# A change to a kernel

A Trainium2 kernel in raw Bass. Each change is traced through the code before it is run; then its result is given, and at the end why.

## The inputs

From the reference program:

~~~python
D_MODEL = 1024
BATCH = 1
SEQ = 256
DEPTH = 2
N_HEADS_A = 8
HEAD_DIM_A = 64
KV_LATENT = 256
IDX_HEADS = 8
IDX_DIM = 64
TOPK_MAX = 256
Q_BLOCK = 128
SSM_D_INNER = 1024
SSM_HEADS = 16
SSM_HEAD_DIM = SSM_D_INNER // SSM_HEADS
SSM_GROUPS = 2
SSM_STATE = 128
SSM_CONV = 4
SSM_CHUNK = 128
SC_WIDTH = D_MODEL
SC_CONV = 3
D_FF = -(-8 * D_MODEL // (3 * 256)) * 256
EPS = 1e-6
A_SIZES = (N_HEADS_A * HEAD_DIM_A, KV_LATENT, IDX_HEADS * IDX_DIM, IDX_DIM, IDX_HEADS)
B_SIZES = (SSM_D_INNER, SSM_D_INNER + 2 * SSM_GROUPS * SSM_STATE, SSM_HEADS)
D_IN_EVEN = sum(A_SIZES) + sum(B_SIZES)
D_OUT_EVEN = N_HEADS_A * HEAD_DIM_A + SSM_D_INNER
DEPTH_2 = 1
HEAD_DIM = 64
FOX_HEADS = 8
SWA_HEADS = 8
SWA_KV_HEADS = 2
SWA_GROUP = SWA_HEADS // SWA_KV_HEADS
WINDOW = 128
ROPE_THETA = 10000.0
N_GROUPS = 8
EXPERTS_PER_GROUP = 8
N_EXPERTS = N_GROUPS * EXPERTS_PER_GROUP
TOP_K = 2
D_EXPERT = D_MODEL // 2
MOE_BLOCK = 128
FOX_W = FOX_HEADS * HEAD_DIM
N_IN = sum(IN_SPLITS)
def setup_inputs(seed=0):
    out = dict(first_inputs(seed))
    for name, value in second_inputs(seed + 1).items():
        if name != "x":
            out[name + "_2"] = value
    return out
def setup_inputs(seed=0):
    import zlib
    import numpy as np
    out = dict(_drawn_inputs(seed))
    spreads = {}
    factors = {'l0_kv_norm': 5.283,
     'l1_ffn_norm': 3.944,
     'b_gate_2': 8.0,
     'attn_sinks_2': 5.156,
     'b_group_2': 8.0,
     'b_expert_2': 7.894,
     'l0_conv_b': 2.671,
     'l0_ssm_norm': 3.369}
    for name, (base, spread) in spreads.items():
        noise = np.random.default_rng([zlib.crc32(name.encode()), seed]).standard_normal(out[name].shape)
        drawn = base * np.exp(spread * noise) if base else spread * noise
        out[name] = __import__('jax').numpy.asarray(drawn.astype(out[name].dtype))
    for name, factor in factors.items():
        out[name] = (out[name] * factor).astype(out[name].dtype)
    return out
~~~

## The kernel

This version passes the check below. Parts that the changes do not touch are left out, as marked.

~~~python
from contextlib import ExitStack
import numpy as np
import concourse.bass as bass
from concourse import mybir
F32 = mybir.dt.float32
F32R = mybir.dt.float32r
I32 = mybir.dt.int32
ALU = mybir.AluOpType
ACT = mybir.ActivationFunctionType
AX_X = mybir.AxisListType.X
P = 128
T = 256
NT = T // P
D = 1024
KD = D // P
# ... lines 16 to 27 left out
D_FF = 2816
NF = D_FF // P
N_GROUPS = 8
PER_GROUP = 8
N_EXPERTS = 64
D_EXPERT = 512
NE = D_EXPERT // P
CAP = 128
SLOTS = 6
# ... lines 37 to 42 stand in the diff
ARENA = 18176
STAT = 1056
LOG1P = [1 / (2 * k + 1) for k in range(8, 0, -1)]
UNITS = [(0, 0, (0, 2, 4, 6), P), (0, 4, (1, 3, 5, 7), P),
         (1, 8, (0, 2), T), (1, 10, (1, 3), T), (1, 12, (4, 6), T), (1, 14, (5, 7), T)]
# ... lines 48 to 60 left out
class PsumOrder:
    def __init__(self, tile_ready, act_drained, dve_drained):
        self.tile_ready = tile_ready
        self.sem = {"act": act_drained, "dve": dve_drained}
        self.at, self.info, self.count = {}, [], {"act": 0, "dve": 0}
        self.n = 0
    def add(self, name, drainer):
        assert name not in self.at, name
        self.at[name] = len(self.info)
        self.n += 1
        self.count[drainer] += 1
        self.info.append((name, drainer, self.n, self.count[drainer]))
    def skip(self):
        self.info.append(None)
    def bank(self, name):
        return self.at[name] % 8
    def ready(self, name):
        return self.tile_ready, self.info[self.at[name]][2]
    def drained(self, name):
        _, drainer, _, k = self.info[self.at[name]]
        return self.sem[drainer], k
    def bank_free(self, name):
        before = self.at[name] - 8
        if before < 0 or self.info[before] is None:
            return None
        return self.drained(self.info[before][0])
class WeightRing:
    def __init__(self, landed):
        self.landed_sem = landed
        self.next = 0
        self.dmas = [0] * SLOTS
        self.last = [None] * SLOTS
        self.unit = {}
    def add(self, name, n_dma, release, slot=None):
        if slot is None:
            slot, self.next = self.next % SLOTS, self.next + 1
        before = self.last[slot]
        self.dmas[slot] += n_dma
        self.unit[name] = (slot, before, 16 * self.dmas[slot])
        self.last[slot] = release
        return slot
    def slot(self, name):
        return self.unit[name][0]
    def landed(self, name):
        slot, _, value = self.unit[name]
# ... lines 106 to 111 stand in the diff
    def __call__(self, ins):
        self.base = self.base + 1
        ins.then_inc(self.sem, 1)
        self.eng.wait_ge(self.sem, self.base)
def program(nc, d, out):
    with ExitStack() as ctx:
        def sb(name, shape, dt=F32):
            return ctx.enter_context(nc.sbuf_tensor(name, shape, dt))
        def sem(name):
            return ctx.enter_context(nc.semaphore(name))
# ... lines 122 to 125 left out
        xn = sb("xn", [P, NT, D])
# ... lines 127 to 129 left out
        with ExitStack() as float32_names:
            ring, xnT, arena = [float32_names.enter_context(nc.sbuf_tensor(name, shape, F32)) for name, shape in (
                ("ring", [P, SLOTS, SLOT]), ("xnT", [P, KD, T]), ("arena", [P, ARENA]))]
        ring_r = [sb(f"ring_r{i}", [P, SLOT], F32R) for i in range(SLOTS)]
        xnT_r, arena_r = sb("xnT_r", [P, KD, T], F32R), sb("arena_r", [P, ARENA], F32R)
# ... lines 135 to 143 left out
        arena_at, stat_at = [0], [0]
        def carve(*shape, of=arena):
            v = part(of, arena_at[0], shape)
            arena_at[0] += int(np.prod(shape))
            return v
# ... lines 149 to 152 left out
        def c(name, a=None, b=None):
            at, width = AT[name]
            a, b = (0, width) if a is None else (a, a + 1 if b is None else b)
            return small[:, at + a:at + b]
# ... lines 157 to 161 left out
        ss, mean, rstd = few(8, NT), few(8, NT), few(8, NT)
# ... lines 163 to 168 left out
        mixT = carve(12, T)
# ... lines 170 to 183 left out
        iw, dt_in, dt, a_dt = few(NT, 8), few(NT, 16), few(NT, 16), few(NT, 16)
        neg_A = few(16)
        acs, acs_exp, end_exp = few(3, 16), few(16), few(16)
        top8 = few(NT, 8)
        sp = few(7, NT * 16)
# ... lines 189 to 199 stand in the diff
        fox_d = carve(2, 512)
        gates = carve(2, KD, T)
        mergedT = xn[:, :, :].rearrange("p a b -> p (a b)").rearrange("p (k t) -> p k t", k=KD)
        stat_mark = stat_at[0]
        stat_at[0] = 240
# ... lines 205 to 209 left out
        arena_at[0] = 0
# ... lines 211 to 230 left out
        psum = ctx.enter_context(nc.psum_tensor("psum", [P, 8, 512], F32))
        small_in, x_in, row_in, router_in = sem("small_in"), sem("x_in"), sem("row_in"), sem("router_in")
        landed = [sem(f"landed{i}") for i in range(SLOTS)]
        tile_ready, act_drained, dve_drained = sem("tile_ready"), sem("act_drained"), sem("dve_drained")
        act_step, dve_step, pool_step = sem("act_step"), sem("dve_step"), sem("pool_step")
        squares, rstd_ready, xn_ready = sem("squares"), sem("rstd_ready"), sem("xn_ready")
        part_used = sem("part_used")
        kv_sq, kv_rstd, ckv_ready = sem("kv_sq"), sem("kv_rstd"), sem("ckv_ready")
        pads_zero = sem("pads_zero")
        logits_masked, probs_raw, sums_inverted, probs_ready = (
            sem("logits_masked"), sem("probs_raw"), sem("sums_inverted"), sem("probs_ready"))
        conv_sum, conv_done = sem("conv_sum"), sem("conv_done")
        il_used, ssm_y, end_sub = sem("il_used"), sem("ssm_y"), sem("end_sub")
        sp_abs, sp_exp, a_ready, a_log_exp = sem("sp_abs"), sem("sp_exp"), sem("a_ready"), sem("a_log_exp")
        xdt_ready, decays_ready = sem("xdt_ready"), sem("decays_ready")
        seg_ready, seg_exp, ssm_w = sem("seg_ready"), sem("seg_exp"), sem("ssm_w")
        state_ready, y_sq, y_rstd, y_ready = sem("state_ready"), sem("y_sq"), sem("y_rstd"), sem("y_ready")
        f_abs, f_exp, log_f_ready = sem("f_abs"), sem("f_exp"), sem("log_f_ready")
        angles, sincos, roped = sem("angles"), sem("sincos"), sem("roped")
# ... lines 250 to 255 stand in the diff
        x_rows, m_sel, m_xg, m_xg_hi, m_xg_lo = sem("x_rows"), sem("m_sel"), sem("m_xg"), sem("m_xg_hi"), sem("m_xg_lo")
        m_small, m_selT, m_gate = sem("m_small"), sem("m_selT"), sem("m_gate")
        m_hi, m_lo, m_unit, m_silu, m_h = sem("m_hi"), sem("m_lo"), sem("m_unit"), sem("m_silu"), sem("m_h")
        m_turned, m_hT_hi, m_hT_lo = sem("m_turned"), sem("m_hT_hi"), sem("m_hT_lo")
# ... lines 260 to 269 stand in the diff
                    before(u)
                    O.add(f"{kind}_l{u}", "dve")
                if 1 <= u <= len(UNITS):
                    O.add(f"{kind}_t{u - 1}", "act")
                if u >= 2:
                    O.add(f"{kind}_o{u - 2}", "dve")
        def plan_out(name):
            for tc, h in RES:
# ... lines 278 to 352 left out
        W = WeightRing(landed)
        for n, last in (("iq", "iq1"), ("misc", "misc1"), ("q", "q1"), ("xb0", "xb1"), ("xb1", "xb3"), ("xb2", "xb5"),
                        ("z0", "z10"), ("z1", "z11")):
            W.add(n, 1, O.ready(last))
        W.add("kv", 2, O.ready("v1"))
        parts = [0]
        def part_release():
            parts[0] += 1
            return part_used, parts[0]
        def plan_rows(name, n, tiles):
# ... lines 363 to 380 stand in the diff
            W.add(n, 1, O.ready(last))
        plan_rows("out2", 2, "out2")
        MOE = []
        for e in range(PER_GROUP):
            MOE += [("w1", e), ("w3", e)] + ([("w2", e - 1)] if e else [])
        MOE.append(("w2", PER_GROUP - 1))
        assert len(MOE) == 3 * PER_GROUP and len(MOE) % SLOTS == 0
        MOE_SLOT = [(W.next + u) % SLOTS for u in range(len(MOE))]
# ... lines 389 to 392 left out
        def slot8(s, n=512):
            return ring[:, s, 0:KD * n].rearrange("p (k n) -> p k n", k=KD)
        def bank(name):
            return psum[:, O.bank(name), :]
# ... lines 397 to 402 stand in the diff
            cc, hq = i // 4, i % 4
            return O.ready(f"y{cc}{hq // 2}") if hq % 2 else (ssm_y, 2 * cc + hq // 2 + 1)
        NORMS = {0: 0, 1: 1, 2: 2, 3: 3, "first": 4, 4: 5, 5: 6, "last": 7}
        GAIN = ["attn_norm", "ffn_norm", "l1_norm", "ffn1_norm", "attn2_norm", "moe_norm"]
# ... lines 407 to 409 left out
        def hi_lo_passes(x_hi, x_lo, u_hi, u_lo):
            return ((x_hi, u_hi), (x_hi, u_lo), (x_lo, u_hi))
        PREFETCH = MOE[:SLOTS]
        @block.sync
        def _(sp):
# ... lines 415 to 418 left out
            def load(name, *pieces):
                if W.vacated(name):
                    sp.wait_ge(*W.vacated(name))
                for dst, src in pieces:
                    sp.dma_start(dst, src).then_inc(landed[W.slot(name)], 16)
# ... lines 424 to 428 left out
            def ffn(n, gate, up, down):
# ... lines 430 to 476 left out
            def expert_load(kind, e, u):
                slot = MOE_SLOT[u]
                if kind == "w2":
                    dst, src = unit_rows_at(slot), d["w2"][bass.ds(e * NE, NE)].rearrange("k p n -> p k n")
                else:
                    dst, src = ring[:, slot, :], d[kind][bass.ds(e, 1)].rearrange("a p n -> p (a n)")
# ... lines 483 to 516 left out
        def _(pe):
            mm = nc.tensor.matmul
            seen = [0]
            def begin(name):
                if O.bank_free(name):
                    pe.wait_ge(*O.bank_free(name))
            def end(name, ins):
                seen[0] += 1
                assert O.ready(name)[1] == seen[0], name
                ins.then_inc(tile_ready, 1)
            def norm_T(n):
                pe.wait_ge(xn_ready, NT * (n + 1))
                for j in range(4):
                    name = f"norm{n}_{j}"
                    begin(name)
                    for kk in range(2):
                        for tc in range(NT):
                            at = kk * T + tc * P
# ... lines 535 to 541 stand in the diff
                begin(name)
                for m in range(count):
                    for k in range(KD):
                        last = mm(bank(name)[:, m * T:(m + 1) * T], w[:, k, (first + m) * P:(first + m + 1) * P],
                                  xnT[:, k, :], start=(k == 0), stop=(k == KD - 1))
                end(name, last)
            def tokens(name, unit, tc, width, n=512):
                w = slot8(W.slot(unit), n)
# ... lines 550 to 554 left out
            def out_rows(name, src, n):
                for tc, h in RES:
                    begin(f"{name}_{tc}{h}")
                for kc in range(4 * n):
                    unit = f"{name}w{kc // 4}"
                    if kc % 4 == 0:
                        pe.wait_ge(*W.landed(unit))
                    for tc, h in RES:
                        last = mm(bank(f"{name}_{tc}{h}"), src[:, kc, tc * P:(tc + 1) * P],
                                  unit_rows(unit)[:, kc % 4, h * 512:(h + 1) * 512],
# ... lines 565 to 570 stand in the diff
                K = KINDS[kind] * NU
                def logits(u):
                    tc, _, heads, w = UNITS[u]
                    name = f"{kind}_l{u}"
                    begin(name)
                    for i, h in enumerate(heads):
# ... lines 577 to 588 left out
                def mix(u):
                    tc, _, heads, w = UNITS[u]
                    name = f"{kind}_o{u}"
                    pe.wait_ge(*O.drained(f"{kind}_t{u}"))
# ... lines 593 to 609 left out
            def ffn(n):
                norm_T(2 * n + 1)
                normed(2 * n + 1)
                base = O.at[f"ffn{n}_11"] + 1
                gu = [psum[:, (base + b) % 8, :] for b in range(2)]
# ... lines 615 to 648 stand in the diff
                pe.wait_ge(ffn_h, (n + 1) * NF)
                down(NF - 1, s[(NF - 1) % FFN_RING], stop=True)
            pe.wait_ge(small_in, 32)
            norm_T(0)
            normed(0)
            pe.wait_ge(*W.landed("iq"))
            for j in range(2):
                channels(f"iq{j}", "iq", 2 * j)
            pe.wait_ge(*W.landed("misc"))
# ... lines 658 to 666 left out
            for name in ("iq0", "iq1", "ik"):
                pe.wait_ge(*O.drained(name))
# ... lines 669 to 676 left out
            pe.wait_ge(*W.landed("q"))
# ... lines 678 to 768 left out
            pe.wait_ge(*O.drained("B_tok"))
# ... lines 770 to 784 left out
            for j in range(4):
                name = f"yT{j}"
                begin(name)
                for kk in range(2):
                    for tc in range(NT):
                        at = kk * T + tc * P
                        last = nc.tensor.transpose(bank(name)[:, at:at + P],
                                                   y_tok[:, tc, (2 * j + kk) * P:(2 * j + kk + 1) * P], ident)
                end(name, last)
            for j in (2, 3):
                pe.wait_ge(*O.drained(f"yT{j}"))
            out_rows("out0", mixT, 3)
            ffn(0)
# ... lines 798 to 817 stand in the diff
            for n in ("fq", "fk"):
                pe.wait_ge(*W.landed(n))
                for j in range(2):
                    channels(f"{n}{j}", n, 2 * j)
            pe.wait_ge(*W.landed("fv"))
            for tc in range(NT):
                tokens(f"fv{tc}", "fv", tc, 512)
            pe.wait_ge(*W.landed("misc2"))
            for tc in range(NT):
                tokens(f"misc2_{tc}", "misc2", tc, 264, 264)
            pe.wait_ge(*W.landed("sq"))
            for tc in range(NT):
                tokens(f"sq{tc}", "sq", tc, 512)
            for n in ("gf", "gs"):
                for j in range(4):
                    if j % 2 == 0:
                        pe.wait_ge(*W.landed(f"{n}{j // 2}"))
# ... lines 835 to 840 left out
            def forget_sums(u):
                tc, _, heads, wd = UNITS[u]
# ... lines 843 to 914 left out
            def expert_in(u, n):
                kind, e = MOE[u]
                pe.wait_ge(m_lo, n * NM + (u + 1))
                dst = psum[:, (H1_BANK if kind == "w1" else H3_BANK)[e % 2], :]
                u_hi, u_lo = w_hi[:, u % HI_SLOTS, :], ring_r[MOE_SLOT[u]]
# ... lines 920 to 925 left out
            def expert_out(u, n, halfway=lambda: None):
# ... lines 927 to 929 left out
                u_hi, u_lo = w_hi[:, u % HI_SLOTS, :], ring_r[MOE_SLOT[u]]
# ... lines 931 to 940 left out
            def gather(n):
                pe.wait_ge(m_sel, n + 1)
                for k in range(KD):
                    dst = psum[:, XG_BANK[k // 4], (k % 4) * CAP:(k % 4 + 1) * CAP]
# ... lines 945 to 988 left out
        def _(act):
            A = nc.scalar.activation
            def square(n, source):
                for tc in range(NT):
                    act.wait_ge(*source(tc))
                    A(xn[:, tc, :], x[:, tc, :], ACT.Square, accum_out=ss[:, NORMS[n], tc:tc + 1]).then_inc(squares, 1)
            def added(name):
                return lambda tc: O.drained(f"{name}_{tc}1")
            def norm_T(n):
                for j in (0, 2):
                    act.wait_ge(*O.ready(f"norm{n}_{j}"))
                    for kk in range(2):
# ... lines 1001 to 1006 stand in the diff
                if len(dst.shape) == 3:
                    src = src.rearrange("p (a b) -> p a b", a=dst.shape[1])
                A(dst, src, func).then_inc(act_drained, 1)
            def attention(kind):
                K = KINDS[kind]
                def probs(u):
# ... lines 1013 to 1015 left out
                    if u >= 2:
                        act.wait_ge(*O.ready(f"{kind}_t{u - 2}"))
# ... lines 1018 to 1022 left out
                    if kind == "swa":
                        act.wait_ge(sink_sub, u + 1)
                        A(sink_e[:, at:at + nh], sink_d[:, at:at + nh], ACT.Exp).then_inc(sink_exp, 1)
                for u in range(NU + 1):
                    if u < NU:
                        probs(u)
# ... lines 1029 to 1040 stand in the diff
            act.wait_ge(*O.ready("iq0"))
            copy("iq0", iqT[:, 0:2, :])
            copy("ik", ikT, T)
            for tc in range(NT):
                act.wait_ge(*O.drained(f"misc{tc}"))
                A(work[:, tc, :], ckv[:, tc, :], ACT.Square, accum_out=ss_kv[:, tc, :]).then_inc(kv_sq, 1)
# ... lines 1047 to 1053 left out
            A(sp[:, 1, :], sp[:, 0, :], ACT.Exp, scale=-1.0).then_inc(sp_exp, 1)
            A(neg_A, c("A_log"), ACT.Exp).then_inc(a_log_exp, 1)
# ... lines 1056 to 1062 left out
            for j in range(6):
                if j >= 2:
                    act.wait_ge(conv_sum, j - 1)
                act.wait_ge(*O.ready(f"xb{j}"))
                A(xp[:, j % 2, :, 3:259], bank2(f"xb{j}"), ACT.Copy).then_inc(act_drained, 1)
# ... lines 1068 to 1087 left out
            A(end_exp, sp[:, 2, 0:16], ACT.Exp).then_inc(decays_ready, 1)
            A(acs_exp, acs[:, 1, :], ACT.Exp).then_inc(decays_ready, 1)
            def seg(i):
                act.wait_ge(*O.drained(f"bc{i // 4}{i % 4}"))
                if i >= 2:
                    act.wait_ge(ssm_w, i - 1)
                A(pr[:, i % 2, :], lm[:, i % 2, :], ACT.Exp).then_inc(seg_exp, 1)
# ... lines 1095 to 1100 left out
            for i in range(4):
                cc, g = i // 2, i % 2
                act.wait_ge(y_gated, i + 1)
                A(xs[:, cc, g * 512:(g + 1) * 512], y_tok[:, cc, g * 512:(g + 1) * 512], ACT.Square,
                  accum_out=ssg[:, cc, g:g + 1]).then_inc(y_sq, 1)
            for j in (0, 2):
                act.wait_ge(*O.ready(f"yT{j}"))
                for kk in range(2):
# ... lines 1109 to 1119 stand in the diff
            norm_T(4)
            copy("fq0", qT[:, 0:2, :])
            copy("fk0", kT[:, 0:2, :])
            for tc in range(NT):
                copy(f"fv{tc}", v_tok[:, tc, :])
            for tc in range(NT):
                act.wait_ge(*O.ready(f"misc2_{tc}"))
                A(f_in[:, tc, :], bank(f"misc2_{tc}")[:, 0:8], ACT.Copy)
                A(rope_x[:, tc, 512:640], bank(f"misc2_{tc}")[:, 8:136], ACT.Copy)
                A(sv[:, tc, :], bank(f"misc2_{tc}")[:, 136:264], ACT.Copy).then_inc(act_drained, 1)
            act.wait_ge(f_abs, 1)
            A(f_u, f_tmp[:, 0, :], ACT.Exp, scale=-1.0).then_inc(f_exp, 1)
# ... lines 1132 to 1134 left out
            A(sin_t[:, :, :], red[:, :, :], ACT.Sin).then_inc(sincos, 1)
            A(cos_t[:, :, :], cosr[:, :, :], ACT.Sin).then_inc(sincos, 1)
            for gi, n in enumerate(("gf", "gs")):
                for j in range(4):
                    act.wait_ge(*O.ready(f"{n}{j}"))
# ... lines 1140 to 1175 left out
            with act.Fori(0, passes) as p:
# ... lines 1177 to 1179 left out
                with act.Fori(0, N_GROUPS) as g:
                    n = act.snap(p * N_GROUPS + g)
                    for u, (kind, e) in enumerate(MOE):
# ... lines 1183 to 1192 left out
                        if kind == "w1":
                            act.wait_ge(m_unit, n * NM + (u + 1))
                            A(h_e[:, e % 2, :], psum[:, H1_BANK[e % 2], :], ACT.Silu).then_inc(m_silu, 1)
# ... lines 1196 to 1200 left out
                    for i in range(2):
                        A(y_hi[:, i * 512:(i + 1) * 512], psum[:, Y_BANK[i], :], ACT.Copy).then_inc(m_y_hi, 1)
# ... lines 1203 to 1207 left out
        def _(dve):
            V = nc.vector
            step = Steps(dve, dve_step)
            def drain(name, ins):
                ins.then_inc(dve_drained, 1)
                dve.wait_ge(*O.drained(name))
            def norm(n):
                for tc in range(NT):
                    dve.wait_ge(rstd_ready, NT * NORMS[n] + tc + 1)
                    V.tensor_scalar(xn[:, tc, :], x[:, tc, :], rstd[:, NORMS[n], tc:tc + 1], None,
                                    ALU.mult).then_inc(xn_ready, 1)
                for j in (1, 3):
                    dve.wait_ge(*O.ready(f"norm{n}_{j}"))
                    for kk in range(2):
                        k = 2 * j + kk
# ... lines 1223 to 1228 stand in the diff
                    dve.wait_ge(rstd_ready, NT * NORMS[n] + tc + 1)
                    V.scalar_tensor_tensor(x[:, tc, :], x[:, tc, :], rstd[:, NORMS[n], tc:tc + 1], norm_row[:, :],
                                           ALU.mult, ALU.mult).then_inc(done, 1)
                    dve.wait_ge(done, tc + 1)
            def add_out(name):
                for tc, h in RES:
                    tile = f"{name}_{tc}{h}"
                    dve.wait_ge(*O.ready(tile))
                    part_x = x[:, tc, h * 512:(h + 1) * 512]
                    drain(tile, V.tensor_tensor(part_x, part_x, bank(tile), ALU.add))
            def copy(name, dst):
                dve.wait_ge(*O.ready(name))
# ... lines 1241 to 1243 left out
                drain(name, V.tensor_copy(dst, src))
# ... lines 1245 to 1255 left out
            def attention(kind, mask_of, dst):
                K = KINDS[kind]
                def masked(u):
# ... lines 1259 to 1272 left out
                    dve.wait_ge(*O.ready(name))
                    dst_l = lm[:, u % 2, :].rearrange("p (a b) -> p a b", a=nh)
                    drain(name, V.scalar_tensor_tensor(dst_l, bank(name).rearrange("p (a b) -> p a b", a=nh), DH ** -0.5,
# ... lines 1276 to 1281 left out
                    if kind == "swa":
                        V.tensor_tensor(sink_d[:, col:col + nh], sinks, m, ALU.subtract).then_inc(sink_sub, 1)
# ... lines 1284 to 1292 left out
                def mixed(u):
                    tc, _, heads, w = UNITS[u]
                    nh, a = len(heads), DH * (heads[0] % 2)
                    name = f"{kind}_o{u}"
                    dve.wait_ge(*O.ready(name))
                    out_u = dst[a:a + DH, heads[0] // 2:heads[0] // 2 + nh, tc * P:(tc + 1) * P]
                    src = bank(name)[a:a + DH, 0:nh * P].rearrange("p (a b) -> p a b", a=nh)
                    drain(name, V.tensor_copy(out_u, src))
                for u in range(NU + 2):
                    if u < NU:
                        masked(u)
                    if 1 <= u <= NU:
                        invert(u - 1)
# ... lines 1306 to 1319 stand in the diff
            copy("iq1", iqT[:, 2:4, :])
            for tc in range(NT):
                name = f"misc{tc}"
                dve.wait_ge(*O.ready(name))
                step(V.tensor_scalar(iw[:, tc, :], bank(name)[:, 256:264], DH ** -0.5 * HEADS ** -0.5, None, ALU.mult))
                step(V.tensor_tensor(dt_in[:, tc, :], bank(name)[:, 264:280], c("dt_bias"), ALU.add))
                drain(name, V.tensor_copy(ckv[:, tc, :], bank(name)[:, 0:256]))
# ... lines 1327 to 1332 left out
            for u, (tc, _, heads, w) in enumerate(UNITS):
                dve.wait_ge(*O.drained(f"il{u}"))
# ... lines 1335 to 1390 left out
            def gather(cc, g):
# ... lines 1392 to 1395 left out
                drain(f"y{cc}{g}", V.tensor_tensor(y, bank(f"y{cc}{g}"), xs[:, cc, cols], ALU.add))
                if cc == 1:
                    dve.wait_ge(*O.ready(f"yo{g}"))
                    t = y_part[:, 0, :]
                    dve.wait_ge(decays_ready, 2)
                    drain(f"yo{g}", V.tensor_tensor(t.rearrange("p (a b) -> p a b", a=8),
# ... lines 1402 to 1422 left out
            for j in (1, 3):
                dve.wait_ge(*O.ready(f"yT{j}"))
                for kk in range(2):
                    k = 2 * j + kk
# ... lines 1427 to 1439 stand in the diff
                step(V.tensor_scalar(sc_conv[:, b, :], cv[:, b, 2:T + 2], c("sc_w", 2 * KD + j), None, ALU.mult))
                for tap in (1, 0):
# ... lines 1442 to 1450 stand in the diff
            for tc in range(NT):
                step(V.tensor_scalar(ang[:, tc, :], c("freq"), pos_f[:, tc:tc + 1], None, ALU.mult))
            step(V.tensor_scalar(rope_k[:, :, :], ang[:, :, :], 1 / (2 * np.pi), ROUND, ALU.mult, ALU.add))
            step(V.tensor_scalar(rope_k[:, :, :], rope_k[:, :, :], ROUND, None, ALU.subtract))
# ... lines 1455 to 1461 left out
            dve.wait_ge(*O.drained("misc2_1"))
# ... lines 1463 to 1471 left out
            dve.wait_ge(*O.ready("fox_c"))
            drain("fox_c", V.tensor_copy(fox_c[:, :, :], bank("fox_c")[:, 0:16].rearrange("p (a b) -> p a b", a=NT)))
            attention("fox", lambda tc: causal_mask[tc], mixT[:, 0:4, :])
            attention("swa", lambda tc: window_mask[tc], mixT[:, 4:8, :])
            for j in range(4):
                for gi, n in enumerate(("pf", "ps")):
                    dve.wait_ge(*O.ready(f"{n}{j}"))
                    drain(f"{n}{j}", V.tensor_tensor(lm[:, gi, :].rearrange("p (a b) -> p a b", a=2), bank2(f"{n}{j}"),
# ... lines 1480 to 1599 left out
        def _(pool):
# ... lines 1601 to 1605 left out
            def norm(n):
                for tc in range(NT):
                    r = NORMS[n]
                    pool.wait_ge(squares, NT * r + tc + 1)
                    inverse_root(ss[:, r, tc:tc + 1], mean[:, r, tc:tc + 1], rstd[:, r, tc:tc + 1], D, rstd_ready)
# ... lines 1611 to 1687 left out
def layout(i):
# ... lines 1689 to 1694 left out
    q, kk = np.arange(P)[:, None], np.arange(P)[None, :]
# ... lines 1696 to 1715 left out
    for name, (at, width) in AT.items():
# ... lines 1717 to 1754 left out
~~~

## The check

Each version is built for the chip and then run in the instruction-level simulator with its race detector on. The run must end, and the outputs must be finite and agree with the reference within bounds. A version can fail by a data race, a semaphore race, a deadlock, NaN or inf, wrong values, a read of memory that it has not written, or a refusal by the build. The simulator fills memory that was never written with NaN and refuses most reads of bytes that still belong to an earlier tile.

## Change 1, to the kernel above

~~~diff
--- before.py
+++ after.py
@@ -37,6 +37,7 @@
 SLOT = 4096
 HI_SLOTS = 3
 FFN_RING = 4
+FFN_WORDS = 3072
 PI = 3.1415925
 TWO_PI = (6.28125, 0.0019350051879882812, 3.019915981956753e-07)
 ROUND = 12582912.0
@@ -106,6 +107,25 @@
         return self.landed_sem[slot], value
     def vacated(self, name):
         return self.unit[name][1]
+class SplitOrder:
+    def __init__(self, high, low):
+        self.high_sem, self.low_sem = high, low
+        self.unit = {}
+    def add(self, name, at, words, release):
+        before = [r for a, w, r in self.places() if a < at + words and at < a + w]
+        self.unit[name] = (len(self.unit) + 1, at, words, release, before)
+    def places(self):
+        return [(at, words, release) for _, at, words, release, _ in self.unit.values()]
+    def high(self, name):
+        return self.high_sem, self.unit[name][0]
+    def low(self, name):
+        return self.low_sem, self.unit[name][0]
+    def vacated(self, name):
+        last = {}
+        for semaphore, value in self.unit[name][4]:
+            at = max(value, last[semaphore.name][1]) if semaphore.name in last else value
+            last[semaphore.name] = (semaphore, at)
+        return list(last.values())
 class Steps:
     def __init__(self, eng, sem):
         self.eng, self.sem, self.base = eng, sem, 0
@@ -189,11 +209,14 @@
         ssg, mean_g, rstd_g = few(NT, 2), few(NT, 2), few(NT, 2)
         ss_kv, mean_kv, rstd_kv = few(NT, 1), few(NT, 1), few(NT, 1)
         arena_at[0] = 0
-        sg_f, h_f = carve(2, T), carve(2, T)
+        xn_lo = carve(KD, T, of=arena_r)
+        sg_f, h_f, h_hi, h_lo = carve(2, T), carve(2, T), carve(2, T, of=arena_r), carve(2, T, of=arena_r)
+        arena_at[0] = KD * T
         c_sb, cv, sc_conv = carve(2, T), carve(2, T + 2), carve(2, T)
-        scT = carve(KD, T)
+        sc_hi, sc_lo = carve(KD, T, of=arena_r), carve(KD, T, of=arena_r)
+        HIGH = [ARENA - FFN_WORDS * (i + 1) for i in range(FFN_RING)]
+        HIGH_OUT1 = [HIGH[2], ARENA - SLOT]
         arena_at[0] = shared
-        mixT2 = mixT[:, 0:8, :]
         arena_at[0] = shared - 4 * T
         sqT, skT, sv = carve(4, T), carve(2, T), carve(NT, P)
         rope_x, rope_a, rope_b = carve(NT, 640), carve(640), carve(640)
@@ -250,6 +273,8 @@
         sink_sub, sink_exp = sem("sink_sub"), sem("sink_exp")
         merged = sem("merged")
         ffn_in, ffn_silu, ffn_h, ffn_part = sem("ffn_in"), sem("ffn_silu"), sem("ffn_h"), sem("ffn_part")
+        h_made, h_rounded, sc_split = sem("h_made"), sem("h_rounded"), sem("sc_split")
+        x_high, w_high, w_low = sem("x_high"), sem("w_high"), sem("w_low")
         sc_ready, x_final, scaled_ready = sem("sc_ready"), sem("x_final"), sem("scaled_ready")
         y_gated = sem("y_gated")
         r_sub, r_exp, r_gate, r_pass = sem("r_sub"), sem("r_exp"), sem("r_gate"), sem("r_pass")
@@ -260,10 +285,11 @@
         m_y_hi, m_y_lo, m_sc, m_scd = sem("m_y_hi"), sem("m_y_lo"), sem("m_sc"), sem("m_scd")
         moe_done, out_ready, out_sent = sem("moe_done"), sem("out_ready"), sem("out_sent")
         O = PsumOrder(tile_ready, act_drained, dve_drained)
+        SPLIT_NORMS = {1: 0, 2: 1, 3: 2}
         RES = [(tc, h) for tc in range(NT) for h in range(2)]
         def plan_norm(n):
             for j in range(4):
-                O.add(f"norm{n}_{j}", "act" if j % 2 == 0 else "dve")
+                O.add(f"norm{n}_{j}", "dve" if n in SPLIT_NORMS or j % 2 else "act")
         def plan_attention(kind, before=lambda u: None):
             for u in range(len(UNITS) + 2):
                 if u < len(UNITS):
@@ -363,18 +389,24 @@
             for i in range(n):
                 W.add(f"{name}w{i}", 1, O.ready(f"{tiles}_11") if i == n - 1 else part_release())
         plan_rows("out0", 3, "out0")
-        FFN_SLOT = {}
+        FFN_SLOT, FFN_HIGH = {}, {0: HIGH, 1: [HIGH[2], HIGH[0], HIGH[1], HIGH[3]]}
+        S = SplitOrder(w_high, w_low)
         def plan_ffn_weights(n):
             for j in range(NF):
                 first = W.next
                 slot = (first + j % FFN_RING) % SLOTS
-                W.add(f"ffn{n}_{j}", 3, (ffn_part, n * (NF - 1) + j + 1) if j < NF - 1 else O.ready(f"ffn{n}_11"), slot)
+                release = (ffn_part, n * (NF - 1) + j + 1) if j < NF - 1 else O.ready(f"ffn{n}_11")
+                W.add(f"ffn{n}_{j}", 3, release, slot)
+                S.add(f"ffn{n}_{j}", FFN_HIGH[n][j % FFN_RING], FFN_WORDS, release)
             FFN_SLOT[n] = [(W.next + b) % SLOTS for b in range(FFN_RING)]
             W.next += FFN_RING
         plan_ffn_weights(0)
         for j in range(KD):
             W.add(f"l1_{j}", 1, O.ready(f"b{j}"))
+            S.add(f"l1_{j}", HIGH[(j + 2) % 3], FFN_WORDS, O.ready(f"b{j}"))
         plan_rows("out1", 2, "out1")
+        for i in range(2):
+            S.add(f"out1w{i}", HIGH_OUT1[i], SLOT, W.last[W.slot(f"out1w{i}")])
         plan_ffn_weights(1)
         for n, last in (("fq", "fq1"), ("fk", "fk1"), ("fv", "fv1"), ("misc2", "misc2_1"), ("sq", "sq1"),
                         ("gf0", "gf1"), ("gf1", "gf3"), ("gs0", "gs1"), ("gs1", "gs3"), ("pf", "pf3"), ("ps", "ps3")):
@@ -397,6 +429,9 @@
         def bank2(name, w=T):
             return bank(name)[:, 0:2 * w].rearrange("p (a b) -> p a b", a=2)
         block = ctx.enter_context(nc.Block())
+        def high_half(name, dtype=F32R):
+            at, words = S.unit[name][1:3]
+            return arena_r[:, at:at + words] if dtype == F32R else arena[:, at:at + words]
         def unit_rows(name):
             return ring[:, W.slot(name), :].rearrange("p (k n) -> p k n", k=4)
         def y_rows_used(i):
@@ -535,7 +570,7 @@
                             last = nc.tensor.transpose(bank(name)[:, at:at + P], xn[:, tc, 2 * j + kk::KD], ident)
                     end(name, last)
             def normed(n):
-                for j in (2, 3):
+                for j in ((3,) if n in SPLIT_NORMS else (2, 3)):
                     pe.wait_ge(*O.drained(f"norm{n}_{j}"))
             def channels(name, unit, first, count=2, n=512):
                 w = slot8(W.slot(unit), n)
@@ -565,6 +600,24 @@
                                   start=(kc == 0), stop=(kc == 4 * n - 1))
                         if kc == 4 * n - 1:
                             end(f"{name}_{tc}{h}", last)
+                    if kc % 4 == 3 and kc < 4 * n - 1:
+                        last.then_inc(part_used, 1)
+            def out_rows_split(name, src_hi, src_lo, n):
+                for tc, h in RES:
+                    begin(f"{name}_{tc}{h}")
+                for kc in range(4 * n):
+                    unit = f"{name}w{kc // 4}"
+                    if kc % 4 == 0:
+                        pe.wait_ge(*S.low(unit))
+                    u_hi, u_lo = high_half(unit), ring_r[W.slot(unit)]
+                    for tc in range(NT):
+                        for i, (a, b) in enumerate(hi_lo_passes(src_hi, src_lo, u_hi, u_lo)):
+                            for h in range(2):
+                                at = kc % 4 * D + h * 512
+                                last = mm(bank(f"{name}_{tc}{h}"), a[:, kc, tc * P:(tc + 1) * P], b[:, at:at + 512],
+                                          start=(kc == 0 and i == 0), stop=(kc == 4 * n - 1 and i == 2))
+                                if kc == 4 * n - 1 and i == 2:
+                                    end(f"{name}_{tc}{h}", last)
                     if kc % 4 == 3 and kc < 4 * n - 1:
                         last.then_inc(part_used, 1)
             def attention(kind, q, k_of, v_of, before=lambda u: None):
@@ -615,34 +668,36 @@
                 for tc, h in RES:
                     begin(f"ffn{n}_{tc}{h}")
                 def gate_up(b, slot):
-                    w = ring[:, slot, 0:2048].rearrange("p (g k n) -> p g k n", g=2, k=KD)
+                    u_hi, u_lo = arena_r[:, FFN_HIGH[n][b % FFN_RING]:][:, 0:FFN_WORDS], ring_r[slot]
                     for m in range(2):
                         for k in range(KD):
-                            last = mm(gu[b % 2][:, m * T:(m + 1) * T], w[:, m, k, :], xnT[:, k, :],
-                                      start=(k == 0), stop=(k == KD - 1))
+                            for i, (a, w) in enumerate(hi_lo_passes(xnT_r, xn_lo, u_hi, u_lo)):
+                                last = mm(gu[b % 2][:, m * T:(m + 1) * T], w[:, (m * KD + k) * P:(m * KD + k + 1) * P],
+                                          a[:, k, :], start=(k == 0 and i == 0), stop=(k == KD - 1 and i == 2))
                     last.then_inc(ffn_in, 1)
                 def down(b, slot, start=False, stop=False):
-                    for tc, h in RES:
-                        last = mm(bank(f"ffn{n}_{tc}{h}"), h_f[:, b % 2, tc * P:(tc + 1) * P],
-                                  ring[:, slot, 2048 + h * 512:2560 + h * 512], start=start, stop=stop,
-                                  skip_group_check=True)
-                        if stop:
-                            end(f"ffn{n}_{tc}{h}", last)
+                    u_hi, u_lo = arena_r[:, FFN_HIGH[n][b % FFN_RING]:][:, 0:FFN_WORDS], ring_r[slot]
+                    for tc in range(NT):
+                        for i, (a, w) in enumerate(hi_lo_passes(h_hi, h_lo, u_hi, u_lo)):
+                            for h in range(2):
+                                last = mm(bank(f"ffn{n}_{tc}{h}"), a[:, b % 2, tc * P:(tc + 1) * P],
+                                          w[:, 2048 + h * 512:2560 + h * 512], start=(start and i == 0),
+                                          stop=(stop and i == 2), skip_group_check=True)
+                                if stop and i == 2:
+                                    end(f"ffn{n}_{tc}{h}", last)
                     if not stop:
                         last.then_inc(ffn_part, 1)
                 s = FFN_SLOT[n]
-                pe.wait_ge(*W.landed(f"ffn{n}_0"))
-                gate_up(0, s[0])
-                pe.wait_ge(*W.landed(f"ffn{n}_1"))
-                gate_up(1, s[1])
+                for j in range(2):
+                    pe.wait_ge(*S.low(f"ffn{n}_{j}"))
+                    gate_up(j, s[j])
                 pe.wait_ge(ffn_h, n * NF + 1)
                 down(0, s[0], start=True)
                 with pe.Fori(0, NF // FFN_RING) as i:
                     for b in range(1, FFN_RING + 1):
                         nxt = b + 1
                         slot = s[nxt % FFN_RING]
-                        if b < FFN_RING or True:
-                            pe.wait_ge(landed[slot], i * (16 * 3) + W.landed(f"ffn{n}_{nxt}")[1])
+                        pe.wait_ge(w_low, i * FFN_RING + S.low(f"ffn{n}_{nxt}")[1])
                         gate_up(nxt, slot)
                         pe.wait_ge(ffn_h, i * FFN_RING + (n * NF + b + 1))
                         down(b, s[b % FFN_RING])
@@ -798,20 +853,21 @@
             norm_T(2)
             normed(2)
             for j in range(KD):
-                pe.wait_ge(*W.landed(f"l1_{j}"))
-                w = ring[:, W.slot(f"l1_{j}"), 0:3072].rearrange("p (k m n) -> p k m n", k=KD, m=3)
+                pe.wait_ge(*S.low(f"l1_{j}"))
+                u_hi, u_lo = high_half(f"l1_{j}"), ring_r[W.slot(f"l1_{j}")]
+                def third(dst, m):
+                    for k in range(KD):
+                        for i, (a, w) in enumerate(hi_lo_passes(xnT_r, xn_lo, u_hi, u_lo)):
+                            last = mm(dst, w[:, (3 * k + m) * P:(3 * k + m + 1) * P], a[:, k, :],
+                                      start=(k == 0 and i == 0), stop=(k == KD - 1 and i == 2))
+                    return last
                 begin(f"cv{j}")
-                for m in range(2):
-                    for k in range(KD):
-                        last = mm(bank(f"cv{j}")[:, m * T:(m + 1) * T], w[:, k, m, :], xnT[:, k, :],
-                                  start=(k == 0), stop=(k == KD - 1))
-                end(f"cv{j}", last)
+                third(bank(f"cv{j}")[:, 0:T], 0)
+                end(f"cv{j}", third(bank(f"cv{j}")[:, T:2 * T], 1))
                 begin(f"b{j}")
-                for k in range(KD):
-                    last = mm(bank(f"b{j}")[:, 0:T], w[:, k, 2, :], xnT[:, k, :], start=(k == 0), stop=(k == KD - 1))
-                end(f"b{j}", last)
-            pe.wait_ge(*O.drained(f"b{KD - 1}"))
-            out_rows("out1", scT, 2)
+                end(f"b{j}", third(bank(f"b{j}")[:, 0:T], 2))
+            pe.wait_ge(sc_split, KD)
+            out_rows_split("out1", sc_hi, sc_lo, 2)
             ffn(1)
             norm_T(4)
             normed(4)
@@ -1001,6 +1057,19 @@
                         k = 2 * j + kk
                         last = A(xnT[:, k, :], bank(f"norm{n}_{j}")[:, kk * T:(kk + 1) * T], ACT.Copy, scale=c(GAIN[n], k))
                     last.then_inc(act_drained, 1)
+            def norm_T_hi(n):
+                for j in range(4):
+                    act.wait_ge(*O.ready(f"norm{n}_{j}"))
+                    for kk in range(2):
+                        k = 2 * j + kk
+                        last = A(xnT_r[:, k, :], bank(f"norm{n}_{j}")[:, kk * T:(kk + 1) * T], ACT.Copy, scale=c(GAIN[n], k))
+                    last.then_inc(x_high, 1)
+            def split(name):
+                act.wait_ge(*W.landed(name))
+                for release in S.vacated(name):
+                    act.wait_ge(*release)
+                hi = high_half(name)
+                A(hi, ring[:, W.slot(name), 0:hi.shape[-1]], ACT.Copy).then_inc(w_high, 1)
             def copy(name, dst, width=512, func=ACT.Copy):
                 act.wait_ge(*O.ready(name))
                 src = bank(name)[:, 0:width]
@@ -1029,12 +1098,21 @@
                     if u >= 1:
                         copy(f"{kind}_t{u - 1}", pT[:, (u - 1) % 2, :])
             def ffn(n):
-                norm_T(2 * n + 1)
+                norm_T_hi(2 * n + 1)
                 base = O.at[f"ffn{n}_11"] + 1
-                with act.Fori(0, NF // 2) as i:
-                    for b in range(2):
-                        act.wait_ge(ffn_in, i * 2 + (n * NF + b + 1))
-                        A(sg_f[:, b, :], psum[:, (base + b) % 8, 0:T], ACT.Silu).then_inc(ffn_silu, 1)
+                def silu(i, b):
+                    act.wait_ge(ffn_in, i * FFN_RING + (n * NF + b + 1))
+                    A(sg_f[:, b % 2, :], psum[:, (base + b % 2) % 8, 0:T],
+                      ACT.Silu).then_inc(ffn_silu, 1)
+                with act.Fori(0, NF // FFN_RING) as i:
+                    for b in range(FFN_RING):
+                        nxt, slot = b + 2, FFN_SLOT[n][(b + 2) % FFN_RING]
+                        act.wait_ge(landed[slot], i * (16 * 3) + W.landed(f"ffn{n}_{nxt}")[1])
+                        A(arena_r[:, FFN_HIGH[n][nxt % FFN_RING]:][:, 0:FFN_WORDS], ring[:, slot, 0:FFN_WORDS],
+                          ACT.Copy).then_inc(w_high, 1)
+                        silu(i, b)
+                for b in range(2):
+                    silu(NF // FFN_RING, b)
             act.wait_ge(small_in, 32)
             square(0, lambda tc: (x_in, 16))
             norm_T(0)
@@ -1109,11 +1187,22 @@
                     k = 2 * j + kk
                     last = A(mixT[:, 4 + k, :], bank(f"yT{j}")[:, kk * T:(kk + 1) * T], ACT.Copy, scale=c("ssm_norm", k))
                 last.then_inc(act_drained, 1)
+            act.wait_ge(*O.ready("yT3"))
+            for j in range(2):
+                split(f"ffn0_{j}")
             square(1, added("out0"))
             ffn(0)
+            split("l1_0")
             square(2, added("ffn0"))
-            norm_T(2)
+            split("l1_1")
+            norm_T_hi(2)
+            for j in range(2, KD):
+                split(f"l1_{j}")
+            split("out1w0")
+            split("out1w1")
+            split("ffn1_0")
             square(3, added("out1"))
+            split("ffn1_1")
             ffn(1)
             square("first", added("ffn1"))
             square(4, lambda tc: (x_final, tc + 1))
@@ -1223,6 +1312,24 @@
                         last = V.tensor_scalar(xnT[:, k, :], bank(f"norm{n}_{j}")[:, kk * T:(kk + 1) * T], c(GAIN[n], k),
                                                None, ALU.mult)
                     last.then_inc(dve_drained, 1)
+            def split(name):
+                dve.wait_ge(*S.high(name))
+                hi, slot = high_half(name, F32), W.slot(name)
+                words = hi.shape[-1]
+                V.tensor_tensor(ring_r[slot][:, 0:words], ring[:, slot, 0:words], hi, ALU.subtract).then_inc(w_low, 1)
+            def norm_lo(n, meanwhile=lambda: None):
+                for tc in range(NT):
+                    dve.wait_ge(rstd_ready, NT * NORMS[n] + tc + 1)
+                    V.tensor_scalar(xn[:, tc, :], x[:, tc, :], rstd[:, NORMS[n], tc:tc + 1], None,
+                                    ALU.mult).then_inc(xn_ready, 1)
+                meanwhile()
+                for j in range(4):
+                    dve.wait_ge(x_high, 4 * SPLIT_NORMS[n] + j + 1)
+                    for kk in range(2):
+                        k = 2 * j + kk
+                        last = V.scalar_tensor_tensor(xn_lo[:, k, :], bank(f"norm{n}_{j}")[:, kk * T:(kk + 1) * T],
+                                                      c(GAIN[n], k), xnT[:, k, :], ALU.mult, ALU.subtract)
+                    last.then_inc(dve_drained, 1)
             def scaled_norm(n, done, row):
                 dve.wait_ge(row_in, row)
                 for tc in range(NT):
@@ -1306,14 +1413,27 @@
                     if u >= 2:
                         mixed(u - 2)
             def ffn(n):
-                norm(2 * n + 1)
+                norm_lo(2 * n + 1, lambda: split(f"ffn{n}_1"))
                 base = O.at[f"ffn{n}_11"] + 1
-                with dve.Fori(0, NF // 2) as i:
-                    for b in range(2):
-                        dve.wait_ge(ffn_silu, i * 2 + (n * NF + b + 1))
-                        V.tensor_tensor(h_f[:, b, :], sg_f[:, b, :], psum[:, (base + b) % 8, T:2 * T],
-                                        ALU.mult).then_inc(ffn_h, 1)
-                add_out(f"ffn{n}")
+                def hidden(i, b):
+                    j, b = i * FFN_RING + (n * NF + b + 1), b % 2
+                    dve.wait_ge(ffn_silu, j)
+                    V.tensor_tensor(h_f[:, b, :], sg_f[:, b, :], psum[:, (base + b) % 8, T:2 * T],
+                                    ALU.mult).then_inc(h_made, 1)
+                    dve.wait_ge(h_made, j)
+                    V.tensor_copy(h_hi[:, b, :], h_f[:, b, :]).then_inc(h_rounded, 1)
+                    dve.wait_ge(h_rounded, j)
+                    V.tensor_tensor(h_lo[:, b, :], h_f[:, b, :], h_hi[:, b, :].bitcast(F32), ALU.subtract).then_inc(ffn_h, 1)
+                with dve.Fori(0, NF // FFN_RING) as i:
+                    for b in range(FFN_RING):
+                        nxt, slot = b + 2, FFN_SLOT[n][(b + 2) % FFN_RING]
+                        dve.wait_ge(w_high, i * FFN_RING + S.high(f"ffn{n}_{nxt}")[1])
+                        V.tensor_tensor(ring_r[slot][:, 0:FFN_WORDS], ring[:, slot, 0:FFN_WORDS],
+                                        arena[:, FFN_HIGH[n][nxt % FFN_RING]:][:, 0:FFN_WORDS],
+                                        ALU.subtract).then_inc(w_low, 1)
+                        hidden(i, b)
+                for b in range(2):
+                    hidden(NF // FFN_RING, b)
             dve.wait_ge(small_in, 32)
             dve.wait_ge(x_in, 16)
             norm(0)
@@ -1427,13 +1547,17 @@
                     last = V.tensor_scalar(mixT[:, 4 + k, :], bank(f"yT{j}")[:, kk * T:(kk + 1) * T], c("ssm_norm", k),
                                            None, ALU.mult)
                 last.then_inc(dve_drained, 1)
+            split("ffn0_0")
             add_out("out0")
             ffn(0)
-            norm(2)
+            split("l1_0")
+            add_out("ffn0")
+            norm_lo(2, lambda: split("l1_1"))
             step(V.memset(cv[:, :, 0:2], 0.0))
             for j in range(KD):
                 b = j % 2
                 name = f"cv{j}"
+                split(f"l1_{j + 2}" if j + 2 < KD else f"out1w{j + 2 - KD}")
                 dve.wait_ge(*O.ready(name))
                 step(V.tensor_copy(c_sb[:, b, :], bank(name)[:, 0:T]))
                 drain(name, V.tensor_tensor(cv[:, b, 2:T + 2], c_sb[:, b, :], bank(name)[:, T:2 * T], ALU.mult))
@@ -1442,9 +1566,14 @@
                     step(V.scalar_tensor_tensor(sc_conv[:, b, :], cv[:, b, tap:tap + T], c("sc_w", tap * KD + j),
                                                 sc_conv[:, b, :], ALU.mult, ALU.add))
                 dve.wait_ge(*O.ready(f"b{j}"))
-                drain(f"b{j}", V.tensor_tensor(scT[:, j, :], sc_conv[:, b, :], bank(f"b{j}")[:, 0:T], ALU.mult))
+                drain(f"b{j}", V.tensor_tensor(sc_conv[:, b, :], sc_conv[:, b, :], bank(f"b{j}")[:, 0:T], ALU.mult))
+                step(V.tensor_copy(sc_hi[:, j, :], sc_conv[:, b, :]))
+                V.tensor_tensor(sc_lo[:, j, :], sc_conv[:, b, :], sc_hi[:, j, :].bitcast(F32),
+                                ALU.subtract).then_inc(sc_split, 1)
+            split("ffn1_0")
             add_out("out1")
             ffn(1)
+            add_out("ffn1")
             scaled_norm("first", x_final, 16)
             norm(4)
             step(V.tensor_copy(pos_f, pos[:, :]))
~~~

### Trace

1. Diff in order.
 - `FFN_WORDS = 3072`.
 - `SplitOrder` numbers split units and keeps the releases of overlapping earlier units.
 - Arena views: `xn_lo`, `h_hi`, `h_lo`, `sc_hi`, `sc_lo`, `HIGH`, `HIGH_OUT1`. `scT` and `mixT2` go.
 - Six semaphores: `h_made`, `h_rounded`, `sc_split`, `x_high`, `w_high`, `w_low`.
 - Norms 1 to 3 are now drained by "dve" alone.
 - Planning adds `S` units for ffn0, l1, out1 and ffn1.
 - PE: three-pass matmuls, waits on `w_low`, `sc_split`.
 - ACT: `norm_T_hi`, `split`, and an ffn loop of four.
 - DVE: `split`, `norm_lo`, `hidden`. `add_out` moves out of `ffn`.

2. Arena words. From 0: `xn_lo` 0–2048, `sg_f` to 2560, `h_f` to 3072, `h_hi` to 3584, `h_lo` to 4096. After `arena_at[0] = KD * T`: `c_sb` 2048–2560, `cv` (2×258) to 3076, `sc_conv` to 3588, `sc_hi` to 5636, `sc_lo` to 7684. `HIGH` = 15104, 12032, 8960, 5888. `HIGH_OUT1` = 8960–13056 and 14080–18176. Nothing passes 18176. `sc_lo` overlaps `HIGH[3]` (5888–8960), and `sc_hi` overlaps `h_lo`.

3. Do those overlaps collide? The last ffn0 unit in `HIGH[3]` is j=19. DVE writes `sc_lo` only after `O.ready("cv0")`, which PE signals after all of ffn0; the Trainium skill's TensorE page has matmuls start and complete in program order. For ffn1, `HIGH[3]` holds unit 3, copied after `norm_T_hi(3)`, whose transposes need `add_out("out1")`. So `sc_lo` has been consumed. `h_lo` is rewritten in ffn1 later still.

4. Is live layer-0 data destroyed by the early `split("ffn0_0")` and `split("ffn0_1")`, at 12032–18176? ACT first waits `O.ready("yT3")`, so every transpose reading `y_tok` is done. `mixT` is still read by `out0`. Its carve offset is left out; `shared - 4 * T` together with eight kept chunks suggests that `shared` is its end. The printed carves after `shared - 1024` (1024+512+256+1280+640+640, then 1024 and 4096) need 9472 words, so `shared` is at most 9728, below 12032. That reading is an inference, but no printed line contradicts it.

5. Unit numbers: ffn0_0..21 are 1..22, l1_0..7 23..30, out1w0/1 31, 32, ffn1 33..54. ACT's order is 0, 1, loop `nxt` 2..21 (5 trips × 4), l1_0, l1_1, l1_2..7, out1w0, out1w1, ffn1_0, ffn1_1, loop. DVE's order is ffn0_0, ffn0_1 in `meanwhile`, loop, l1_0, l1_1, then j=0..5 give l1_2..7, j=6 and 7 give out1w0/1, then ffn1_0 and ffn1_1. Both match the numbers.

6. Loop values. First trip, b=0: unit 2, `silu(0)`, `hidden(0)` with j=1. Middle, i=2, b=3: unit 13, index 11, j=12. Last, i=4, b=3: unit 21, index 19; the tail does 20 and 21, so `ffn_h` reaches 22. In `j, b = ..., b % 2` the right side is evaluated first, so j uses the old b. `h_made` and `h_rounded` share the count. PE's last `down(21, s[1])` uses 21%4=1, correct.

7. The ACT loop never calls `S.vacated`. Can unit 6 overwrite unit 2's high half while PE reads it? It waits on `landed[slot]` with `i * (16 * 3)`. The ring release for unit 6 is `down(2)`'s `ffn_part`, and the high place uses the same j%4. The load's own `sp` loop is left out; under that recorded release, landing implies vacating. For ffn1 units 2 and 3, the wait in `norm_T_hi(3)` puts them after `out1`.

8. Deadlock in the ffn loop? DVE needs unit b+2 before `hidden(b)`. Unit b+2 needs `down(b-2)`, which needs `ffn_h` for b-2 and `gate_up(b-1)` on unit b-1, both earlier on DVE. For b=2: unit 4 needs `down(0)`, which needs `hidden(0)`. No cycle.

9. Deadlock in l1? l1_3 sits at `HIGH[2]` and waits for `b0`; DVE asks for it at j=1. l1_6 waits for `b3`, asked at j=4. out1w0 spans `HIGH[2]` and part of `HIGH[1]`, so it waits for `b6`, and DVE asks for it at j=6 before draining `cv6`. Can PE finish `b6` then? l1_6 low came at j=4; by alternation cv6 and b6 reuse the banks of cv2 and b2, drained at j=2. Yes. out1w1 needs `b7`: l1_7 low came at j=5, and cv3/b3 are drained. Possible as well.

10. ffn1_0 at `HIGH[2]` waits for out1w0's release, `part_used` 3 (out0 gives 2). `out_rows_split` increments it after kc=3, by the last instruction of that chunk. ffn1_1 waits for `out1_11`; DVE takes it only inside `norm_lo(3)`, after `add_out("out1")`. Both orders can run.

11. Norm banks: ACT reads norm_j, raises `x_high`; DVE waits `4 * SPLIT_NORMS[n] + j + 1`, giving 1–4, 5–8, 9–12. Reads of one bank are thus serial. `normed` waiting only for norm_3 covers 0–2, as all drain on DVE in order, and its wait on `x_high` covers `xnT_r`.

12. `h_hi[b%2]` against `down(b-2)`: `hidden(b)` needs `gate_up(b)`, which PE issues after `down(b-2)`. The gate bank for b+2 is written after `ffn_h` b+1. `sg_f` follows the same chain.

13. Does the low subtraction clobber its input? It writes `ring_r` over `ring` element for element; ACT's read precedes it through `w_high`. DVE's reading of `sc_conv` for `sc_lo` has no wait, but its overwrite is two trips later on the same FIFO queue, with several `step` completions between. PE gets `sc_split` = 8 before `out1`.

14. Operands: `(3 * k + m) * P` matches the old "k m n" layout, and `(m * KD + k) * P` the old "g k n". Both matmul operands are float32r views. Moving sizes are 256 and 512, one bank. DVE takes one PSUM input per instruction. `start` occurs once per down bank; `third` finishes half one before half two starts, and the PSUM page says only bits are cleared, never data.

15. `mixT2` is gone and no printed line uses it; the `out2` call is left out. Space does not grow.

16. No fault found. The riskiest new access is ACT's unguarded copy into the high places in the loop, closed by `landed[slot]` following the ring release. The early split at 12032–18176 is closed by `act.wait_ge(*O.ready("yT3"))` and the bound on `shared`. The forecast is a pass, with what remains in omitted lines as the doubt.

Verdict before the run: it passes the check (chance of passing: 80 in 100).

### Result

The version read memory that it had not written, or went out of bounds.

~~~text
RuntimeError: Attempt to read data for sbuf tensor arena (id: 16) accessed memory that's potentially conflicting with
  - arena_r (line 139, 
~~~

## Trying a fix

The message, cut after `(line 139, `, reports a read through `arena` (id 16) of bytes now held by `arena_r`. Both names cover one memory, since `arena` is allocated inside `float32_names`. ACT's `split("ffn0_0")` writes its rounded half through `arena_r`. DVE waits for `S.high`, then reads that half back through `high_half(name, F32)`, whose F32 branch returns `arena`; that change-1 line most likely set it off. The order is right, the name is not. The ffn loop's `arena[:, FFN_HIGH...]` repeats the slip, and `norm_lo` reads `xnT` after ACT wrote `xnT_r`. A repair must read through the name that wrote, with float32 elements, as `h_hi[:, b, :].bitcast(F32)` and `sc_hi` already do. Changing the writes instead would move the slip to the matmul operands.

~~~diff
--- before.py
+++ after.py
@@ -432,5 +432,6 @@
         def high_half(name, dtype=F32R):
             at, words = S.unit[name][1:3]
-            return arena_r[:, at:at + words] if dtype == F32R else arena[:, at:at + words]
+            half = arena_r[:, at:at + words]
+            return half if dtype == F32R else half.bitcast(F32)
         def unit_rows(name):
             return ring[:, W.slot(name), :].rearrange("p (k n) -> p k n", k=4)
@@ -1329,5 +1330,6 @@
                         k = 2 * j + kk
                         last = V.scalar_tensor_tensor(xn_lo[:, k, :], bank(f"norm{n}_{j}")[:, kk * T:(kk + 1) * T],
-                                                      c(GAIN[n], k), xnT[:, k, :], ALU.mult, ALU.subtract)
+                                                      c(GAIN[n], k), xnT_r[:, k, :].bitcast(F32), ALU.mult,
+                                                      ALU.subtract)
                     last.then_inc(dve_drained, 1)
             def scaled_norm(n, done, row):
@@ -1430,5 +1432,5 @@
                         dve.wait_ge(w_high, i * FFN_RING + S.high(f"ffn{n}_{nxt}")[1])
                         V.tensor_tensor(ring_r[slot][:, 0:FFN_WORDS], ring[:, slot, 0:FFN_WORDS],
-                                        arena[:, FFN_HIGH[n][nxt % FFN_RING]:][:, 0:FFN_WORDS],
+                                        arena_r[:, FFN_HIGH[n][nxt % FFN_RING]:][:, 0:FFN_WORDS].bitcast(F32),
                                         ALU.subtract).then_inc(w_low, 1)
                         hidden(i, b)
~~~

All three read-backs now use the name that wrote the bytes, with unchanged addresses, counts and semaphores. `bitcast` keeps the width, so `hi.shape[-1]` stays 3072 or 4096. Reads of `ring` still come before `ring_r` is written, and `c_sb`, `cv` and `sc_conv` are written through `arena` before they are read there. The first fault stopped the run early, so a race or a deadlock in the new ffn and l1 order could still be hidden; a pass is more likely. Chance of passing: 80 in 100.

The patched version passed the check.

The pass confirms that reading the high halves under the name that wrote them is accepted, and that no further fault the check can see lay behind it. The patched version was not run on a chip. The bytes, order and waits are as before, so the patch only quiets the check; it gives up no overlap and no part of the change. No run tested its three places separately. `split` could also take the `bitcast` itself.

## Why change 1 failed

The simulator refuses most reads of bytes under a tensor other than the one that last wrote them; the rule comes from the message and the stated check. Before the change, the printed norms wrote `xnT` and the matmuls read `xnT` under that one name, and the ffn loop read its weights through `ring` alone, so no printed line that the change replaced crossed names.

A chip sees the same bytes, ordered by `w_high` and `x_high`, so by the code only the checker objects; not run on a chip.

The trace in hindsight. No step visited the name under which the high halves are read. Step 11 closed with the wait on `x_high` "covers `xnT_r`", although DVE reads `xnT[:, k, :]` there. Step 13 noted that `ring_r` lies over `ring` and checked only order and clobbering. Step 14 checked PE's float32r operands and DVE's PSUM inputs, without DVE's `hi` operand. The assumption was that an alias may be read once a semaphore orders it.

The change's own text marked the places: `.bitcast(F32)` on `h_hi` and `sc_hi`, but plain `arena[...]` and `xnT[...]` for the other high halves.

Step 16's "No fault found" is the false conclusion. It named ACT's copy into the high places in the loop as the riskiest access; the failing access is a DVE read of a high half under `arena`, likely the one in `split("ffn0_0")`, before the loop. The recounts of step 2 (`sc_lo` ending at 7684), step 4 (9472 words) and step 10 (`part_used` 3) hold.

To carry over. Where a change writes a buffer through one tensor name and reads it through another laid over the same bytes, match the name of each read to the last writer as well as the semaphore. A `.bitcast` on some such reads and not on others marks the places to look.
